# Two-layer trunk with memory attention, pooled mixing, sparse attention, RMS norm

A Trainium2 kernel in Tile, and a series of changes to it. Each change is traced through the code, then its result is given.

The kernel runs 256 tokens through two layers. Each layer projects to queries, gates and values, attends to a memory, adds pooled mixing or three-branch sparse attention, and projects back; a final RMS scaling then writes the output. `project` streams weights through `raw` into `wh` and `wl`, and every `mm3` product is three TensorE matmuls over high and low float32r parts, accumulated in PSUM. Generators queued with `later` hold the attention, transposes and loads, and `pump` runs one step of them after each weight group. All tiles come from tagged pools of fixed buffer counts, and the order between engines follows from the reads and writes of those tiles. A slot passes to the next tile of its tag only after the accesses to the earlier one.

## The inputs

The reference program's inputs, by name, type and shape:

~~~text
x: float32 [1, 256, 2048]
mem: float32 [1, 256, 2048]
positions: int32 [1, 256]
norm_g: float32 [2, 2048]
mem_norm_g: float32 [2, 2048]
w_mem_kv: float32 [2, 2048, 1024]
w_out: float32 [2, 2048, 2048]
a_w_in: float32 [1, 2048, 4096]
a_w_pool: float32 [1, 4, 384, 384]
a_pool_scale: float32 [1, 1536]
b_w_in: float32 [1, 2048, 4132]
kv_norm_g: float32 [2048]
w_kv: float32 [2048, 3072]
cmp_pe: float32 [2, 32, 128]
cmp_w1: float32 [2, 4096, 256]
cmp_w2: float32 [2, 256, 128]
final_g: float32 [2048]
~~~

## The kernel

This version passes the check below.

~~~python
import math
from collections import deque
import numpy as np
import concourse.bass as bass
import concourse.tile as tile
from concourse import mybir
from concourse._compat import with_exitstack
F32 = mybir.dt.float32
F32R = mybir.dt.float32r
BF16 = mybir.dt.bfloat16
I32 = mybir.dt.int32
AF = mybir.ActivationFunctionType
ALU = mybir.AluOpType
AX = mybir.AxisListType
PSUM = bass.MemoryType.PSUM
DRAM = bass.MemoryType.DRAM
P = 128
S = 256
D = 2048
KT = D // P
HD = 128
SCALE = HD ** -0.5
EPS = 1e-6
NEG = -2.0 ** 100
POOL_WINDOWS = (2, 4, 8, 16)
NCMP = 15
MAGIC = 12582912.0
C_BT = 0
BT_W = 144 + 128
C_M1 = C_BT + 4 * BT_W
C_MC = C_M1 + 256
C_RV = C_MC + 32
C_INV = C_RV + 2
C_N = C_INV + 16
def const_array():
    c = np.zeros((P, C_N), np.float32)
    t = np.arange(S)
    for gi, win in enumerate(POOL_WINDOWS):
        s_ = np.arange(S)[:, None]
        b = ((s_ <= t) & (s_ > t - win)) / np.minimum(t + 1, win) - (s_ == t)
        o = C_BT + gi * BT_W
        c[:, o:o + 144] = b[:128, :144]
        c[:, o + 144:o + BT_W] = b[128:, 128:]
    p = np.arange(P)[:, None]
    c[:, C_M1:C_M1 + 256] = np.where(np.arange(256)[None, :] <= p + 128, 0.0, NEG)
    n = np.arange(16)[None, :]
    for a in range(2):
        ok = (n < NCMP) & (16 * n + 31 <= p + 128 * a)
        c[:, C_MC + 16 * a:C_MC + 16 * a + 16] = np.where(ok, 0.0, NEG)
        c[:, C_RV + a] = (p[:, 0] + 128 * a) >= 31
    c[:, C_INV:C_INV + 16] = (500000.0 ** (-np.arange(16, dtype=np.float64) * 2.0 / 32)).astype(np.float32)[None, :]
    return c
def first_array(inputs):
    rows = [np.asarray(inputs[n]).reshape(-1, P) for n in ("mem_norm_g", "norm_g", "kv_norm_g", "a_pool_scale", "cmp_pe")]
    return np.ascontiguousarray(np.concatenate([np.eye(P, dtype=np.float32)] + [r.T for r in rows], axis=1))
@with_exitstack
def tile_trunk(ctx, tc, x, mem, xt, memt, positions, w_mem_kv, w_out, a_w_in, a_w_pool, b_w_in, w_kv, cmp_w1, cmp_w2,
               final_g, first, consts, out):
    nc = tc.nc
    V, A, G, T = nc.vector, nc.scalar, nc.gpsimd, nc.tensor
    def pool(name, bufs, **kw):
        return ctx.enter_context(tc.tile_pool(name=name, bufs=bufs, **kw))
    cp = pool("cp", 1)
    big = pool("big", 2)
    wr = pool("wr", 4)
    wsp = pool("wsp", 4)
    kvp = pool("kvp", 1)
    wk = pool("wk", 2)
    sm = pool("sm", 4)
    pj = pool("pj", 4, space=PSUM)
    ms = pool("ms", 3, space=PSUM)
    ot = pool("ot", 1, space=PSUM)
    dr = pool("dr", 1, space=DRAM)
    def f32(ap):
        return ap.bitcast(F32)
    bg = deque()
    def pump():
        while bg:
            try:
                return next(bg[0])
            except StopIteration:
                bg.popleft()
    def flush(upto=None):
        while bg and (upto is None or upto in bg):
            pump()
    def later(gen):
        bg.append(gen)
        return gen
    def natural():
        return wk.tile([P, 2, 512], F32, name="nat", tag="nat", bufs=3)
    def pst(name):
        return ms.tile([P, 512], F32, name=name, tag="ms")
    def qpair():
        return [wk.tile([P, S], F32R, name=f"q{i}", tag="q", bufs=6) for i in range(2)]
    def split_scaled(hi, lo, src, scale):
        A.activation(hi, src, AF.Copy, scale=scale)
        V.scalar_tensor_tensor(lo, src, scale, f32(hi), op0=ALU.mult, op1=ALU.subtract)
    def split(hi, lo, src):
        A.copy(hi, src)
        V.tensor_tensor(out=lo, in0=src, in1=f32(hi), op=ALU.subtract)
    def mm3(o, s, m, start, stop, **kw):
        T.matmul(o, s[0], m[1], start=start, stop=False, **kw)
        T.matmul(o, s[0], m[0], start=False, stop=False, **kw)
        T.matmul(o, s[1], m[0], start=False, stop=stop, **kw)
    def wload(src, gain=None, dst=None):
        a, n = src.shape[1], src.shape[2]
        raw = wr.tile([P, 1024], F32, name="raw")[:, 0:a * n].rearrange("p (a n) -> p a n", n=n)
        nc.sync.dma_start(raw, src)
        wh, wl = dst or [wsp.tile([P, 1024], F32R, name=z)[:, 0:a * n].rearrange("p (a n) -> p a n", n=n)
                         for z in ("wh", "wl")]
        if gain is None:
            split(wh, wl, raw)
        else:
            for i in range(a):
                split_scaled(wh[:, i, :], wl[:, i, :], raw[:, i, :], gain[:, i:i + 1])
        return wh, wl
    def project(w, c0, nw, xs, gain=None, groups=None, pp=None, done=True, pre=None):
        wv = w.rearrange("(kt p) n -> p kt n", p=P)
        fresh = pp is None
        if fresh:
            pp = [pj.tile([P, 512], F32, name=f"pp{s}", tag="pp")[:, 0:nw] for s in range(2)]
        groups = list(range(KT // 2)) if groups is None else groups
        for i, kg in enumerate(groups):
            if pre:
                pre(kg)
            wt = wload(wv[:, 2 * kg:2 * kg + 2, c0:c0 + nw], gain[:, 2 * kg:2 * kg + 2] if gain is not None else None)
            for a in range(2):
                k = 2 * kg + a
                first = fresh and i == 0 and a == 0
                last = done and i == len(groups) - 1 and a == 1
                for s in range(2):
                    r = slice(s * P, (s + 1) * P)
                    mm3(pp[s], [z[:, r] for z in xs[k]], [z[:, a, :] for z in wt], first, last)
            pump()
        return pp
    def rstd_of(ss, name):
        n = ss.shape[1]
        v = cp.tile([P, n], F32, name=name + "_v")
        V.reduce_sum(v, ss, axis=AX.X)
        V.tensor_scalar(v, v, 1.0 / D, EPS, op0=ALU.mult, op1=ALU.add)
        r = cp.tile([P, n], F32, name=name)
        G.tensor_tensor(out=r, in0=v, in1=mhalf.to_broadcast([P, n]), op=ALU.pow)
        return r
    def big_pair(name):
        h = big.tile([P, KT, S], F32R, name=name + "h", tag="bigh")
        l = big.tile([P, KT, S], F32R, name=name + "l", tag="bigl")
        return [(h[:, k, :], l[:, k, :]) for k in range(KT)]
    def square_sum(src, acc):
        jk = wk.tile([P, 512], BF16, name="sqj", tag="sqj", bufs=1)[:, 0:src.shape[1]]
        A.activation(jk, src, AF.Square, accum_out=acc)
    def two_T(nat, k0, dst, gain=None):
        ps = pst("psT").rearrange("p (a s) -> p a s", s=S)
        n = len(dst)
        for a in range(n):
            for t in range(2):
                T.transpose(ps[:, a, t * P:(t + 1) * P], nat[:, t, (k0 + a) * P:(k0 + a + 1) * P], ident)
        for a in range(n):
            if gain is None:
                split(*dst[a], ps[:, a, :])
            else:
                split_scaled(*dst[a], ps[:, a, :], gain[:, a:a + 1])
    def rows_scaled(pp, r, nw):
        nat = natural()
        for t in range(2):
            A.activation(nat[:, t, 0:nw], pp[t][:, 0:nw], AF.Copy, scale=r[:, t:t + 1])
        return nat
    def silu_gate(pp, r, nw):
        gn = natural()
        for t in range(2):
            A.activation(gn[:, t, 0:nw], pp[t], AF.Silu, scale=r[:, t:t + 1])
        return gn
    def values(pp, r, vv):
        for t in range(2):
            split_scaled(vv[0][:, t, :], vv[1][:, t, :], pp[t], r[:, t:t + 1])
    def keys_T(nat, hi, lo):
        for h0 in (0, 2):
            ps = pst("psH").rearrange("p (a s) -> p a s", s=S)
            for a in range(2):
                for t in range(2):
                    T.transpose(ps[:, a, t * P:(t + 1) * P], nat[:, t, (h0 + a) * P:(h0 + a + 1) * P], ident)
            split(hi[:, h0:h0 + 2], lo[:, h0:h0 + 2], ps.rearrange("p a (t m) -> p a t m", m=P))
            yield
    def q_T(nat, h):
        ps = pst("psQ")[:, 0:S]
        for t in range(2):
            T.transpose(ps[:, t * P:(t + 1) * P], nat[:, t, h * P:(h + 1) * P], ident)
        q = qpair()
        split(q[0], q[1], ps)
        return q
    def gate_T(gn, h):
        ps = pst("psG")[:, 0:S]
        for t in range(2):
            T.transpose(ps[:, t * P:(t + 1) * P], gn[:, t, h * P:(h + 1) * P], ident)
        gt = wk.tile([P, S], F32, name="gt", tag="gt", bufs=4)
        A.copy(gt, ps)
        return gt
    def gated_out(o, gt, yh, yl):
        y = wk.tile([P, S], F32, name="yf", tag="yf", bufs=2)
        V.tensor_tensor(out=y, in0=o, in1=gt, op=ALU.mult)
        A.copy(yh, y)
        G.tensor_tensor(out=yl, in0=y, in1=f32(yh), op=ALU.subtract)
    def mem_attention(qn, gn, kT, vv, ys):
        qs, gt, pms = {}, {}, {}
        def scores(h):
            sc = pst("scm").rearrange("p (t m) -> p t m", m=S)
            for t in range(2):
                r = slice(t * P, (t + 1) * P)
                mm3(sc[:, t, :], [z[:, r] for z in qs[h]], [z[:, h, :] for z in kT], True, True)
            mx = sm.tile([P, 2], F32, name="mmx")
            V.reduce_max(mx, sc, axis=AX.X)
            V.tensor_scalar(mx, mx, -SCALE, None, op0=ALU.mult)
            pm = wk.tile([P, 800], F32, name="pm", tag="pm", bufs=2)[:, 0:512].rearrange("p (t m) -> p t m", m=S)
            su = sm.tile([P, 2], F32, name="msu")
            for t in range(2):
                A.activation(pm[:, t, :], sc[:, t, :], AF.Exp, bias=mx[:, t:t + 1], scale=SCALE,
                             accum_out=su[:, t:t + 1])
            V.reciprocal(su, su)
            for t in range(2):
                V.tensor_scalar(pm[:, t, :], pm[:, t, :], su[:, t:t + 1], None, op0=ALU.mult)
            pms[h] = pm
        def transposed(h):
            ps = pst("ptm").rearrange("p (a s) -> p a s", s=S)
            for m in range(2):
                for t in range(2):
                    T.transpose(ps[:, m, t * P:(t + 1) * P], pms[h][:, t, m * P:(m + 1) * P], ident)
            pt = [wk.tile([P, 2, S], F32R, name=f"pA{i}", tag=f"pA{i}") for i in range(2)]
            split(*pt, ps)
            pms[h] = pt
        def outs(h):
            o = ot.tile([P, 512], F32, name="o_m", tag="ot")[:, 0:S]
            for m in range(2):
                mm3(o, [z[:, m, h * HD:(h + 1) * HD] for z in vv], [z[:, m, :] for z in pms[h]], m == 0, m == 1)
            gated_out(o, gt[h], *ys[h])
        qs[0] = q_T(qn, 0)
        yield
        for i in range(5):
            if i < 4:
                scores(i)
                yield
            if i + 1 < 4:
                qs[i + 1] = q_T(qn, i + 1)
            if i < 4:
                gt[i] = gate_T(gn, i)
                yield
            if i:
                transposed(i - 1)
                yield
                outs(i - 1)
                yield
    fst = cp.tile([P, 128 + 156], F32, name="fst")
    nc.sync.dma_start(fst, first)
    ident, cols = fst[:, 0:128], fst[:, 128:]
    memg = [cols[:, 0:16], cols[:, 16:32]]
    ng = [cols[:, 32:48], cols[:, 48:64]]
    kvg = cols[:, 64:80]
    psc = cols[:, 80:92]
    pecol = [cols[:, 92:124], cols[:, 124:156]]
    cst = cp.tile([P, C_N], F32, name="cst")
    mask1 = cst[:, C_M1:C_M1 + 256]
    mask0 = cst[:, C_M1 + 128:C_M1 + 256]
    invf = cst[:, C_INV:C_INV + 16]
    mhalf = cp.tile([P, 1], F32, name="mhalf")
    G.memset(mhalf, -0.5)
    posi = cp.tile([P, 3], I32, name="posi")
    G.memset(posi, 0)
    wz = wk.tile([P, 512], BF16, name="wz", tag="sqj", bufs=1)
    V.memset(wz, 0.0)
    wo = ot.tile([P, 512], F32, name="wo", tag="ot")
    for i in range(11):
        T.matmul(wo, wz[:, 0:128], wz, start=i == 0, stop=i == 10)
    trig = cp.tile([P, 3, 2, 32], F32, name="trig")
    def rotary_tables():
        nc.sync.dma_start(cst, consts)
        nc.sync.dma_start(posi[:, 0:2], positions.rearrange("o (t p) -> p (o t)", p=P))
        for g in range(4):
            nc.sync.dma_start(posi[16 * g:16 * g + NCMP, 2:3],
                              positions[0, 31:31 + 16 * NCMP - 15:16].rearrange("(n o) -> n o", o=1))
        yield
        yield
        posf = cp.tile([P, 3], F32, name="posf")
        V.tensor_copy(posf, posi)
        ang = wk.tile([P, 48], F32, name="ang", tag="rp1", bufs=1)
        kk = wk.tile([P, 48], F32, name="kk", tag="rp2", bufs=1)
        for a in range(3):
            V.tensor_scalar(ang[:, 16 * a:16 * a + 16], invf, posf[:, a:a + 1], None, op0=ALU.mult)
        V.tensor_scalar(kk, ang, 1.0 / (2 * math.pi), MAGIC, op0=ALU.mult, op1=ALU.add)
        V.tensor_scalar(kk, kk, -MAGIC, None, op0=ALU.add)
        yield
        rem = 2 * math.pi
        for bits in (5, 14, 22, None):
            piece = rem if bits is None else math.floor(rem * 2 ** bits) / 2 ** bits
            rem -= piece
            V.scalar_tensor_tensor(ang, kk, -piece, ang, op0=ALU.mult, op1=ALU.add)
        V.tensor_scalar(ang, ang, 3.1415925, -3.1415925, op0=ALU.min, op1=ALU.max)
        yield
        angv = ang.rearrange("p (a j) -> p a j", j=16)
        sn = cp.tile([P, 3, 16], F32, name="sn")
        A.activation(sn, angv, AF.Sin)
        hs = cp.tile([P, 3, 16], F32, name="hs")
        A.activation(hs, angv, AF.Sin, scale=0.5)
        V.tensor_tensor(out=hs, in0=hs, in1=hs, op=ALU.mult)
        V.tensor_scalar(trig[:, :, 0, 0:16], hs, -2.0, 1.0, op0=ALU.mult, op1=ALU.add)
        V.tensor_scalar(trig[:, :, 0, 16:32], hs, -2.0, 1.0, op0=ALU.mult, op1=ALU.add)
        V.tensor_scalar(trig[:, :, 1, 0:16], sn, -1.0, None, op0=ALU.mult)
        V.tensor_copy(trig[:, :, 1, 16:32], sn)
        yield
    def rope(v, h, a0, na, np_=P):
        cb = trig[:np_, a0:a0 + na, 0, :].unsqueeze(2).to_broadcast([np_, na, h, 32])
        sl = trig[:np_, a0:a0 + na, 1, 0:16].unsqueeze(2).to_broadcast([np_, na, h, 16])
        sh = trig[:np_, a0:a0 + na, 1, 16:32].unsqueeze(2).to_broadcast([np_, na, h, 16])
        t1 = wk.tile([P, 2, 4, 32], F32, name="rp1", tag="rp1", bufs=1)[:np_, 0:na, 0:h, :]
        t2 = wk.tile([P, 2, 4, 32], F32, name="rp2", tag="rp2", bufs=1)[:np_, 0:na, 0:h, :]
        V.tensor_tensor(out=t1, in0=v[:, :, :, 0:32], in1=cb, op=ALU.mult)
        V.tensor_tensor(out=t2[:, :, :, 0:16], in0=v[:, :, :, 16:32], in1=sl, op=ALU.mult)
        V.tensor_tensor(out=t2[:, :, :, 16:32], in0=v[:, :, :, 0:16], in1=sh, op=ALU.mult)
        V.tensor_tensor(out=v[:, :, :, 0:32], in0=t1, in1=t2, op=ALU.add)
    def heads(nat, n):
        return nat[:, :, 0:n * HD].rearrange("p t (h d) -> p t h d", d=HD)
    memT = big_pair("mt")
    mv = mem[0].rearrange("(t p) d -> p t d", p=P)
    mss = cp.tile([P, 2, 4], F32, name="mss")
    def split_T(src, c, n, dst, gain=None):
        rt = natural().rearrange("p t n -> p (t n)")[:, 0:n * S].rearrange("p (k s) -> p k s", s=S)
        nc.sync.dma_start(rt, src[:, c:c + n, :])
        for i in range(n):
            if gain is None:
                split(*dst[c + i], rt[:, i, :])
            else:
                split_scaled(*dst[c + i], rt[:, i, :], gain[:, c + i:c + i + 1])
    def pre_mem(kg):
        if kg in (0, 1):
            split_T(memt, 2 * kg, 2, memT)
        elif kg % 2 == 0:
            split_T(memt, 2 * kg, 4, memT)
    def squares(src, acc):
        for c in range(4):
            xn = natural()
            nc.sync.dma_start(xn, src[:, :, c * 512:(c + 1) * 512])
            yield
            for t in range(2):
                square_sum(xn[:, t, :], acc[:, t, c:c + 1])
            yield
    kT0 = kvp.tile([P, 2, 4, S], F32R, name="ak", tag="ak")
    v0 = kvp.tile([P, 2, 2, 512], F32R, name="av", tag="av")
    kT0, v0 = [kT0[:, i] for i in range(2)], [v0[:, i] for i in range(2)]
    pp = project(w_mem_kv[0], 0, 512, memT, memg[0], pre=pre_mem)
    sq = later(squares(mv, mss))
    p1 = project(w_mem_kv[0], 512, 512, memT, memg[0])
    flush(sq)
    rm = rstd_of(mss, "rm")
    later(keys_T(rows_scaled(pp, rm, 512), *[z.rearrange("p h (t m) -> p h t m", m=P) for z in kT0]))
    x0 = big_pair("x0")
    xv = x[0].rearrange("(t p) d -> p t d", p=P)
    xss = cp.tile([P, 2, 4], F32, name="xss")
    def x_parts():
        for c in range(0, KT, 4):
            split_T(xt, c, 4, x0, ng[0])
            yield
    values(p1, rm, v0)
    later(rotary_tables())
    later(x_parts())
    later(squares(xv, xss))
    kT1 = kvp.tile([P, 2, 4, S], F32R, name="bk", tag="bk")
    v1 = kvp.tile([P, 2, 2, 512], F32R, name="bv", tag="bv")
    kT1, v1 = [kT1[:, i] for i in range(2)], [v1[:, i] for i in range(2)]
    pp = project(w_mem_kv[1], 0, 512, memT, memg[1])
    later(keys_T(rows_scaled(pp, rm, 512), *[z.rearrange("p h (t m) -> p h t m", m=P) for z in kT1]))
    pp = project(w_mem_kv[1], 512, 512, memT, memg[1])
    values(pp, rm, v1)
    flush()
    rx = rstd_of(xss, "rx")
    y0 = big_pair("y0")
    qn = rows_scaled(project(a_w_in[0], 3072, 512, x0), rx, 512)
    gn = silu_gate(project(a_w_in[0], 3584, 512, x0), rx, 512)
    later(mem_attention(qn, gn, kT0, v0, y0[12:]))
    def pooled(g, un, ds_, wps):
        bt = cst[:, C_BT + g * BT_W:C_BT + (g + 1) * BT_W]
        wpv = a_w_pool[0, g].rearrange("(a p) n -> p a n", p=P)
        for c in range(3):
            pool_, tags = (kvp, ("vc0", "vc1")) if c == 2 else (wk, ("pB0", "pB1"))
            dst = [pool_.tile([P, 512], F32R, name=f"wp{i}", tag=tags[i])[:, 0:384]
                   .rearrange("p (a n) -> p a n", n=384) for i in range(2)]
            wps.append(wload(wpv[:, c:c + 1, :], dst=dst))
            ps = pst("pool")[:, 0:S]
            c_ = slice(c * P, (c + 1) * P)
            T.matmul(ps[:, 0:144], un[:, 0, c_], bt[:, 0:144], start=True, stop=False, skip_group_check=True)
            T.matmul(ps[:, 128:256], un[:, 1, c_], bt[:, 144:272], start=False, stop=True, skip_group_check=True)
            d = qpair()
            split(d[0], d[1], ps)
            ds_.append(d)
            yield
    def mixed(g, sg, ds_, wps):
        for t in range(2):
            ps = pst("mix")[:, 0:384]
            r = slice(t * P, (t + 1) * P)
            for c in range(3):
                mm3(ps, [z[:, r] for z in ds_[c]], [z[:, 0, :] for z in wps[c]], c == 0, c == 2)
            V.tensor_tensor(out=sg[:, t, 0:384], in0=ps, in1=sg[:, t, 0:384], op=ALU.mult)
            yield
        for c0, n in ((0, 2), (2, 1)):
            k = 3 * g + c0
            two_T(sg, c0, y0[k:k + n], psc[:, k:k + n])
            yield
    for g in range(4):
        un = rows_scaled(project(a_w_in[0], 384 * g, 384, x0), rx, 384)
        if g == 0:
            flush()
        ds_, wps = [], []
        pl = later(pooled(g, un, ds_, wps))
        sg = silu_gate(project(a_w_in[0], 1536 + 384 * g, 384, x0), rx, 384)
        flush(pl)
        mx_ = later(mixed(g, sg, ds_, wps))
    h1d = dr.tile([S, D], F32, name="h1d")
    h1v = h1d.rearrange("(t p) d -> p t d", p=P)
    ov = out[0].rearrange("(t p) d -> p t d", p=P)
    h1 = big_pair("h1")
    ss1 = cp.tile([P, 2, 4], F32, name="ss1")
    def h1_T(xr, c):
        yield
        for j in range(2):
            k = 4 * c + 2 * j
            two_T(xr, 2 * j, h1[k:k + 2])
            yield
    for c in range(4):
        n_ = slice(c * 512, (c + 1) * 512)
        if c == 0:
            pp = project(w_out[0], 0, 512, y0, groups=[6, 7, 0, 1, 2, 3], done=False)
            flush()
            pp = project(w_out[0], 0, 512, y0, groups=[4, 5], pp=pp)
        else:
            pp = project(w_out[0], c * 512, 512, y0)
        xr = natural()
        nc.sync.dma_start(xr, xv[:, :, n_])
        for t in range(2):
            V.tensor_tensor(out=xr[:, t, :], in0=pp[t], in1=xr[:, t, :], op=ALU.add)
            square_sum(xr[:, t, :], ss1[:, t, c:c + 1])
        nc.gpsimd.dma_start(h1v[:, :, n_], xr)
        later(h1_T(xr, c))
    bw = b_w_in[0]
    pp = project(bw, 3108, 512, h1, ng[1], groups=[0, 1, 2, 3, 4, 5], done=False)
    flush()
    pp = project(bw, 3108, 512, h1, ng[1], groups=[6, 7], pp=pp)
    r1 = rstd_of(ss1, "r1")
    nr1 = cp.tile([P, 2], F32, name="nr1")
    V.tensor_scalar(nr1, r1, -1.0, None, op0=ALU.mult)
    y1 = big_pair("y1")
    qn = rows_scaled(pp, r1, 512)
    gn = silu_gate(project(bw, 3620, 512, h1, ng[1]), r1, 512)
    later(mem_attention(qn, gn, kT1, v1, y1[12:]))
    kcn = kvp.tile([64, 128], F32, name="kcn")
    vs = kvp.tile([P, 2, 2, 512], F32R, name="vs", tag="ak")
    vw = kvp.tile([P, 2, 2, 512], F32R, name="vw", tag="av")
    vs, vw = [vs[:, i] for i in range(2)], [vw[:, i] for i in range(2)]
    vc = [kvp.tile([P, 4, HD], F32R, name=f"vc{i}", tag=f"vc{i}") for i in range(2)]
    def compress(idx, nat):
        zs = [kvp.tile([P, 32, 4, 16], F32R, name=f"z{i}", tag=("bk", "bv")[i]) for i in range(2)]
        pe = pecol[idx]
        for g in range(4):
            z = wk.tile([P, 800], F32, name="z", tag="pm", bufs=2)[:, 0:512].rearrange("p (l n) -> p l n", n=16)
            ps = pst("psC")[:, 0:S]
            for t in range(2):
                T.transpose(ps[:, t * P:(t + 1) * P], nat[:, t, g * P:(g + 1) * P], ident)
            G.memset(z[:, 16:32, 15:16], 0.0)
            pv = ps.rearrange("p (n l) -> p l n", l=16)
            V.tensor_tensor(out=z[:, 0:16, :], in0=pv, in1=pe[:, 0:16].unsqueeze(2).to_broadcast([P, 16, 16]), op=ALU.add)
            V.tensor_tensor(out=z[:, 16:32, 0:15], in0=pv[:, :, 1:16],
                            in1=pe[:, 16:32].unsqueeze(2).to_broadcast([P, 16, 15]), op=ALU.add)
            split(zs[0][:, :, g, :], zs[1][:, :, g, :], z)
            yield
        yield
        w1 = cmp_w1[idx].rearrange("(l p) n -> p l n", p=P)
        hp = ot.tile([P, 512], F32, name="hp", tag="ot")[0:64, 0:256]
        for lg in range(8):
            wt = wload(w1[:, 4 * lg:4 * lg + 4, :])
            for a in range(4):
                l = 4 * lg + a
                mm3(hp, [z[:, l, :, :] for z in zs], [z[:, a, :] for z in wt], l == 0, l == 31)
            yield
        hn = wk.tile([64, 256], F32, name="hn", tag="pm", bufs=2)
        A.activation(hn, hp, AF.Silu)
        yield
        ps = pst("hT")[:, 0:128].rearrange("p (a n) -> p a n", n=64)
        for a in range(2):
            T.transpose(ps[:, a, :], hn[:, a * P:(a + 1) * P], ident[:64, :64])
        hh = [z[:, 0:128].rearrange("p (a n) -> p a n", n=64) for z in qpair()]
        split(*hh, ps)
        w2 = wload(cmp_w2[idx].rearrange("(a p) n -> p a n", p=P))
        yield
        if idx == 0:
            o = ot.tile([P, 512], F32, name="kco", tag="ot")[0:64, 0:128]
            for a in range(2):
                mm3(o, [z[:, a, :] for z in hh], [z[:, a, :] for z in w2], a == 0, a == 1)
            V.tensor_copy(kcn, o)
            rope(kcn.unsqueeze(1).unsqueeze(1), 1, 2, 1, 64)
        else:
            o = ot.tile([P, 512], F32, name="vco", tag="ot")[0:16, :].rearrange("p (g d) -> p g d", d=HD)
            for g in range(4):
                n_ = slice(16 * g, 16 * g + 16)
                for a in range(2):
                    mm3(o[:, g, :], [z[:, a, n_] for z in hh], [z[:, a, :] for z in w2], a == 0, a == 1)
            split(vc[0][0:16], vc[1][0:16], o)
        yield
    kcr = rows_scaled(project(w_kv, 0, 512, h1, kvg), r1, 512)
    pp = project(w_kv, 512, 512, h1, kvg)
    flush()
    later(compress(0, kcr))
    vcn = rows_scaled(pp, r1, 512)
    values(project(w_kv, 1536, 512, h1, kvg), r1, vs)
    later(compress(1, vcn))
    values(project(w_kv, 2560, 512, h1, kvg), r1, vw)
    ksn = rows_scaled(project(w_kv, 1024, 512, h1, kvg), r1, 512)
    rope(heads(ksn, 4), 4, 0, 2)
    flush()
    kn = [kvp.tile([P, 4, 528], F32R, name=f"kn{i}", tag=("bk", "bv")[i]) for i in range(2)]
    def cmp_keys():
        ps = pst("kcT")[:, 0:64]
        T.transpose(ps, kcn, ident[:64, :64])
        split(*[z[:, :, 0:16] for z in kn], ps.rearrange("p (g n) -> p g n", n=16))
        yield
    def keys_of(off):
        return [z[:, :, 16:528].rearrange("p g (t b m) -> p g t b m", b=2, m=128)[:, :, :, off, :] for z in kn]
    later(cmp_keys())
    later(keys_T(ksn, *keys_of(0)))
    kwn = rows_scaled(project(w_kv, 2048, 512, h1, kvg), r1, 512)
    rope(heads(kwn, 4), 4, 0, 2)
    later(keys_T(kwn, *keys_of(1)))
    gates = cp.tile([P, 2, 36], F32, name="gates")
    def nsa_heads():
        qs, gt, pms = {}, {}, {}
        def scores(g, h):
            q0, q1 = [z[:, 0:P] for z in qs[g, h]], [z[:, P:S] for z in qs[g, h]]
            pm = wk.tile([P, 800], F32, name="pm", tag="pm", bufs=2)
            s0, s1 = pst("sc0"), pst("sc1")
            mm3(s0[:, 0:272], q0, [z[:, g, 0:272] for z in kn], True, True)
            mm3(s0[:, 272:400], q1, [z[:, g, 400:528] for z in kn], True, True)
            mm3(s1[:, 0:400], q1, [z[:, g, 0:400] for z in kn], True, True)
            mx = sm.tile([P, 2, 3], F32, name="nmx")
            su = sm.tile([P, 2, 3], F32, name="nsu")
            half = sm.tile([P, 1], F32, name="half")
            low = -3.0e38
            def masked(o, n, src, mk, start, acc):
                dst = pm[:, o:o + n]
                if len(src.shape) == 3:
                    dst, mk = [z.rearrange("p (a m) -> p a m", m=128) for z in (dst, mk)]
                V.tensor_tensor_reduce(dst, src, mk, 1.0, start, ALU.add, ALU.max, acc)
            masked(0, 16, s0[:, 0:16], cst[:, C_MC:C_MC + 16], low, mx[:, 0, 0:1])
            masked(16, 128, s0[:, 16:144], mask0, low, mx[:, 0, 1:2])
            masked(144, 128, s0[:, 144:272], mask0, low, mx[:, 0, 2:3])
            masked(672, 128, s0[:, 272:400], mask0, low, half)
            masked(272, 16, s1[:, 0:16], cst[:, C_MC + 16:C_MC + 32], low, mx[:, 1, 0:1])
            masked(288, 256, s1[:, 16:400].rearrange("p (a m) -> p a m", m=128)[:, ::2, :], mask1, low, mx[:, 1, 1:2])
            masked(544, 128, s1[:, 144:272], mask1[:, 0:128], half, mx[:, 1, 2:3])
            segs = [(0, 16, 0, 0), (16, 128, 0, 1), (144, 128, 0, 2), (272, 16, 1, 0), (288, 256, 1, 1), (544, 256, 1, 2)]
            V.tensor_scalar(mx, mx, -SCALE, None, op0=ALU.mult)
            for o, n, t, b in segs:
                A.activation(pm[:, o:o + n], pm[:, o:o + n], AF.Exp, bias=mx[:, t, b:b + 1], scale=SCALE,
                             accum_out=su[:, t, b:b + 1])
            cf = sm.tile([P, 2, 3], F32, name="ncf")
            V.reciprocal(cf, su)
            hd = 3 * g + h
            V.tensor_tensor(out=cf, in0=cf, in1=gates[:, :, 3 * hd:3 * hd + 3], op=ALU.mult)
            for o, n, t, b in segs:
                V.tensor_scalar(pm[:, o:o + n], pm[:, o:o + n], cf[:, t, b:b + 1], None, op0=ALU.mult)
            pms[g, h] = pm
        def transposed(g, h):
            pm = pms[g, h]
            pa = pst("ptA").rearrange("p (a s) -> p a s", s=S)
            for a in range(2):
                T.transpose(pa[:, a, 0:P], pm[:, 16 + 128 * a:144 + 128 * a], ident)
                T.transpose(pa[:, a, P:S], pm[:, 288 + 256 * a:416 + 256 * a], ident)
            pA = [wk.tile([P, 2, S], F32R, name=f"pA{i}", tag=f"pA{i}") for i in range(2)]
            split(*pA, pa)
            pb = pst("ptB")
            for a in range(2):
                T.transpose(pb[:, a * P:(a + 1) * P], pm[:, 416 + 256 * a:544 + 256 * a], ident)
                T.transpose(pb[0:16, 256 + a * P:256 + (a + 1) * P], pm[:, 272 * a:272 * a + 16], ident)
            pB = [wk.tile([P, 512], F32R, name=f"pB{i}", tag=f"pB{i}") for i in range(2)]
            split(*[z[0:16, 256:512] for z in pB], pb[0:16, 256:512])
            split(*[z[:, 0:256] for z in pB], pb[:, 0:256])
            pms[g, h] = pA, pB
        def outs(g, h):
            pA, pB = pms.pop((g, h))
            hd = 3 * g + h
            o = ot.tile([P, 512], F32, name="o_n", tag="ot")[:, 0:S]
            d_ = slice(g * HD, (g + 1) * HD)
            kw = dict(skip_group_check=True)
            mm3(o, [z[:, 0, d_] for z in vs], [z[:, 0, :] for z in pA], True, False, **kw)
            mm3(o, [z[:, 0, d_] for z in vw], [z[:, 1, :] for z in pA], False, False, **kw)
            mm3(o[:, P:S], [z[:, 1, d_] for z in vs], [z[:, 0:128] for z in pB], False, False, **kw)
            mm3(o[:, P:S], [z[:, 1, d_] for z in vw], [z[:, 128:256] for z in pB], False, False, **kw)
            mm3(o, [z[0:16, g, :] for z in vc], [z[0:16, 256:512] for z in pB], False, True, **kw)
            gated_out(o, gt.pop((g, h)), *y1[hd])
        todo = [(g, h) for g in (3, 0, 1, 2) for h in range(3)]
        def ready(i, what):
            while i < len(todo) and todo[i][0] not in what:
                yield
        yield from ready(0, qns)
        qs[todo[0]] = q_T(qns[todo[0][0]], todo[0][1])
        yield
        for i in range(len(todo) + 1):
            last = i >= len(todo) - 3
            if i < len(todo):
                scores(*todo[i])
                yield
            if i + 1 < len(todo):
                yield from ready(i + 1, qns)
                qs[todo[i + 1]] = q_T(qns[todo[i + 1][0]], todo[i + 1][1])
            yield
            if i:
                j = i - 1
                transposed(*todo[j])
                if not last:
                    yield
                yield from ready(j, gns)
                gt[todo[j]] = gate_T(gns[todo[j][0]], todo[j][1])
                yield
                outs(*todo[j])
                done.append(todo[j])
                yield
    qns, gns, done = {}, {}, []
    def project_q(g):
        pq = project(bw, 384 * g, 420 if g == 3 else 384, h1, ng[1])
        if g == 3:
            for t in range(2):
                A.activation(gates[:, t, :], pq[t][:, 384:420], AF.Exp, scale=nr1[:, t:t + 1])
            V.tensor_scalar(gates, gates, 1.0, None, op0=ALU.add)
            V.reciprocal(gates, gates)
            for t in range(2):
                gc = gates[:, t, :].rearrange("p (h b) -> p h b", b=3)[:, :, 0]
                V.tensor_scalar(gc, gc, cst[:, C_RV + t:C_RV + t + 1], None, op0=ALU.mult)
        qn = rows_scaled(pq, r1, 384)
        rope(heads(qn, 3), 3, 0, 2)
        qns[g] = qn
    def project_gate(g):
        gns[g] = silu_gate(project(bw, 1572 + 384 * g, 384, h1, ng[1]), r1, 384)
    for g in (3, 0, 1, 2):
        project_q(g)
        if g == 3:
            later(nsa_heads())
        project_gate(g)
    fgv = final_g.rearrange("(o n) -> o n", o=1)
    ss2 = cp.tile([P, 2, 8], F32, name="ss2")
    V.memset(ss2, 0.0)
    hg = [kvp.tile([P, D], F32, name=f"hg{t}", tag=("ak", "av")[t]) for t in range(2)]
    early, mid, rest = [6, 7, 5, 0], [1, 2], [4, 3]
    def heads_done(n):
        while len(done) < n:
            pump()
    def residual(n_):
        xr = natural()
        nc.sync.dma_start(xr[:, :, 0:n_.stop - n_.start], h1v[:, :, n_])
        fgb = wk.tile([P, 512], F32, name="fgb", tag="pm", bufs=2)[:, 0:n_.stop - n_.start]
        nc.sync.dma_start(fgb, fgv[:, n_].to_broadcast([P, n_.stop - n_.start]))
        return xr, fgb
    def finish(pp_, xr, fgb, n_, t, part):
        w_ = n_.stop - n_.start
        V.tensor_tensor(out=xr[:, t, 0:w_], in0=pp_, in1=xr[:, t, 0:w_], op=ALU.add)
        square_sum(xr[:, t, 0:w_], ss2[:, t, part:part + 1])
        V.tensor_tensor(out=hg[t][:, n_], in0=xr[:, t, 0:w_], in1=fgb, op=ALU.mult)
    def store(t):
        r2 = rstd_of(ss2[:, t:t + 1, :], f"r2_{t}")
        for i, (o, n) in enumerate(((0, 512), (1280, 384), (512, 768), (1664, 384))):
            z = hg[t][:, o:o + n]
            if i % 2:
                A.activation(z, z, AF.Copy, scale=r2)
            else:
                V.tensor_scalar(z, z, r2, None, op0=ALU.mult)
            (nc.scalar if i % 2 else nc.sync).dma_start(ov[:, t, o:o + n], z)
    cn = [slice(512 * c, 512 * c + 512) for c in range(3)] + [slice(1536, 1792), slice(1792, 2048)]
    heads_done(6)
    p0 = project(w_out[1], 0, 512, y1, groups=early, done=False)
    p1 = project(w_out[1], 512, 512, y1, groups=early, done=False)
    heads_done(9)
    p0 = project(w_out[1], 0, 512, y1, groups=mid, pp=p0, done=False)
    p1 = project(w_out[1], 512, 512, y1, groups=mid, pp=p1, done=False)
    flush()
    p0 = project(w_out[1], 0, 512, y1, groups=rest, pp=p0)
    z0 = residual(cn[0])
    for t in range(2):
        finish(p0[t], *z0, cn[0], t, 0)
    p1 = project(w_out[1], 512, 512, y1, groups=rest, pp=p1)
    z1 = residual(cn[1])
    for t in range(2):
        finish(p1[t], *z1, cn[1], t, 1)
    lw = [big.tile([P, KT, 256], F32R, name=f"lw{i}", tag=("bigh", "bigl")[i]) for i in range(2)]
    wv = w_out[1].rearrange("(kt p) n -> p kt n", p=P)
    def last_weights():
        for kq in range(4):
            k_ = slice(4 * kq, 4 * kq + 4)
            wload(wv[:, k_, cn[4]], dst=[z[:, k_, :] for z in lw])
            yield
            yield
    later(last_weights())
    p2 = project(w_out[1], 1024, 512, y1)
    z2 = residual(cn[2])
    for t in range(2):
        finish(p2[t], *z2, cn[2], t, 2)
    p3 = project(w_out[1], 1536, 256, y1)
    z3, z4 = residual(cn[3]), None
    flush()
    for t in range(2):
        finish(p3[t], *z3, cn[3], t, 3)
    z4 = residual(cn[4])
    for t in range(2):
        p4 = pj.tile([P, 512], F32, name="p4", tag="pp")[:, 0:256]
        r = slice(t * P, (t + 1) * P)
        for k in range(KT):
            mm3(p4, [z[:, r] for z in y1[k]], [z[:, k, :] for z in lw], k == 0, k == KT - 1)
        finish(p4, *z4, cn[4], t, 4)
        store(t)
_INS = ['x', 'mem', 'positions', 'w_mem_kv', 'w_out', 'a_w_in', 'a_w_pool', 'b_w_in', 'w_kv', 'cmp_w1', 'cmp_w2',
        'final_g']
_OUTS = [((1, 256, 2048), 'float32')]
def kernel(**inputs):
    import concourse.bacc as _bacc
    from concourse.bass_utils import run_bass_kernel_spmd as _run
    nc = _bacc.Bacc("TRN2", target_bir_lowering=False, num_devices=1)
    arrays, args = {}, []
    arrs = [(n, np.ascontiguousarray(inputs[n])) for n in _INS]
    for n in ("x", "mem"):
        arrs.append((n + "t", np.ascontiguousarray(inputs[n][0].T.reshape(KT, P, S).transpose(1, 0, 2))))
    arrs = arrs[:2] + arrs[-2:] + arrs[2:-2]
    arrs += [("first", first_array(inputs)), ("consts", const_array())]
    for name, a in arrs:
        arrays[f"in_{name}_dram"] = a
        args.append(nc.dram_tensor(f"in_{name}_dram", a.shape, mybir.dt.from_np(a.dtype), kind="ExternalInput").ap())
    for i, (shape, dtype) in enumerate(_OUTS):
        dt = mybir.dt.from_np(np.dtype(dtype))
        args.append(nc.dram_tensor(f"out_{i}_dram", shape, dt, kind="ExternalOutput").ap())
    with tile.TileContext(nc, schedule_with_timeline_sim=True) as tc:
        tile_trunk(tc, *args)
    r = _run(nc, [arrays], core_ids=[0])
    got = tuple(r.results[0][f"out_{i}_dram"] for i in range(len(_OUTS)))
    return got[0]
~~~

## The check

Each version is built for the chip and then run in the instruction-level simulator with its race detector on. The run must end, and the outputs must be finite and agree with the reference within bounds. A version can fail by a data race (a PSUM bank conflict among them), a semaphore race, a deadlock, NaN or inf, wrong values, a read of memory that it has not written, or a refusal by the build. The simulator fills memory that was never written with NaN and refuses most reads of bytes that still belong to an earlier tile. Tile gives a tile its slot at its first write; tiles of one tag take their slots in the order in which the code first writes them, while other ready work may be reordered; a deadlock over slots is found when the kernel is built.

## Change 1, to the kernel above

~~~diff
--- before.py
+++ after.py
@@ -91,7 +91,7 @@
     def pst(name):
         return ms.tile([P, 512], F32, name=name, tag="ms")
     def qpair():
-        return [wk.tile([P, S], F32R, name=f"q{i}", tag="q", bufs=6) for i in range(2)]
+        return [wk.tile([P, S], F32R, name=f"q{i}", tag="q", bufs=4) for i in range(2)]
     def split_scaled(hi, lo, src, scale):
         A.activation(hi, src, AF.Copy, scale=scale)
         V.scalar_tensor_tensor(lo, src, scale, f32(hi), op0=ALU.mult, op1=ALU.subtract)
@@ -102,10 +102,12 @@
         T.matmul(o, s[0], m[1], start=start, stop=False, **kw)
         T.matmul(o, s[0], m[0], start=False, stop=False, **kw)
         T.matmul(o, s[1], m[0], start=False, stop=stop, **kw)
-    def wload(src, gain=None, dst=None):
+    def wload(src, gain=None, dst=None, parts=1):
         a, n = src.shape[1], src.shape[2]
         raw = wr.tile([P, 1024], F32, name="raw")[:, 0:a * n].rearrange("p (a n) -> p a n", n=n)
-        nc.sync.dma_start(raw, src)
+        for i in range(parts):
+            i_ = slice(i * a // parts, (i + 1) * a // parts)
+            nc.sync.dma_start(raw[:, i_, :], src[:, i_, :])
         wh, wl = dst or [wsp.tile([P, 1024], F32R, name=z)[:, 0:a * n].rearrange("p (a n) -> p a n", n=n)
                          for z in ("wh", "wl")]
         if gain is None:
@@ -191,7 +193,7 @@
         ps = pst("psG")[:, 0:S]
         for t in range(2):
             T.transpose(ps[:, t * P:(t + 1) * P], gn[:, t, h * P:(h + 1) * P], ident)
-        gt = wk.tile([P, S], F32, name="gt", tag="gt", bufs=4)
+        gt = wk.tile([P, S], F32, name="gt", tag="gt", bufs=5)
         A.copy(gt, ps)
         return gt
     def gated_out(o, gt, yh, yl):
@@ -200,7 +202,12 @@
         A.copy(yh, y)
         G.tensor_tensor(out=yl, in0=y, in1=f32(yh), op=ALU.subtract)
     def mem_attention(qn, gn, kT, vv, ys):
-        qs, gt, pms = {}, {}, {}
+        qs, gt = [], []
+        for h in range(4):
+            qs.append(q_T(qn, h))
+            if h % 2:
+                yield
+        pms = {}
         def scores(h):
             sc = pst("scm").rearrange("p (t m) -> p t m", m=S)
             for t in range(2):
@@ -231,22 +238,22 @@
             for m in range(2):
                 mm3(o, [z[:, m, h * HD:(h + 1) * HD] for z in vv], [z[:, m, :] for z in pms[h]], m == 0, m == 1)
             gated_out(o, gt[h], *ys[h])
-        qs[0] = q_T(qn, 0)
-        yield
-        for i in range(5):
-            if i < 4:
-                scores(i)
-                yield
-            if i + 1 < 4:
-                qs[i + 1] = q_T(qn, i + 1)
-            if i < 4:
-                gt[i] = gate_T(gn, i)
-                yield
-            if i:
-                transposed(i - 1)
-                yield
-                outs(i - 1)
-                yield
+        scores(0)
+        gt.append(gate_T(gn, 0))
+        yield
+        scores(1)
+        gt.append(gate_T(gn, 1))
+        yield
+        gt.append(gate_T(gn, 2))
+        gt.append(gate_T(gn, 3))
+        yield
+        for h in range(4):
+            transposed(h)
+            yield
+            outs(h)
+            if h + 2 < 4:
+                scores(h + 2)
+            yield
     fst = cp.tile([P, 128 + 156], F32, name="fst")
     nc.sync.dma_start(fst, first)
     ident, cols = fst[:, 0:128], fst[:, 128:]
@@ -334,7 +341,7 @@
             split_T(memt, 2 * kg, 4, memT)
     def squares(src, acc):
         for c in range(4):
-            xn = natural()
+            xn = wk.tile([P, 2, 512], F32, name="sqn", tag="sqn", bufs=1)
             nc.sync.dma_start(xn, src[:, :, c * 512:(c + 1) * 512])
             yield
             for t in range(2):
@@ -482,7 +489,7 @@
         ps = pst("hT")[:, 0:128].rearrange("p (a n) -> p a n", n=64)
         for a in range(2):
             T.transpose(ps[:, a, :], hn[:, a * P:(a + 1) * P], ident[:64, :64])
-        hh = [z[:, 0:128].rearrange("p (a n) -> p a n", n=64) for z in qpair()]
+        hh = [wk.tile([P, 2, 64], F32R, name=f"hh{i}", tag=f"hh{i}", bufs=1) for i in range(2)]
         split(*hh, ps)
         w2 = wload(cmp_w2[idx].rearrange("(a p) n -> p a n", p=P))
         yield
~~~

The change cuts the "q" tag to four buffers, raises "gt" to five, gives `squares` and `hh` their own tiles, adds a `parts` argument to `wload`, and makes `mem_attention` call `q_T` for all heads before `scores(0)`. Two things are to be checked: whether every "q" tile can obtain a slot in the order `mem_attention` writes them, and whether all SBUF pools together fit in a partition.

`mem_attention` now calls `q_T` four times before `scores(0)`, so eight "q" tiles are first written in sequence against four slots. Heads 0 and 1 fill them. The `psQ` tiles of heads 2 and 3 then hold two of the three "ms" slots until their `split` can write. Those of heads 0 and 1 are freed by their own splits, so `scores(0)` gets the third. Its `mm3` calls read only pair 0 and `kT`, are ready, and release pair 0 to head 2; `scores(1)` does the same for head 3. No circle closes in `mem_attention`.

Per partition, `wk` holds "nat" 12 KB, "q" 4, "sqj" 1, "gt" 5, "yf" 2, "pm" 6.25, "pA0"/"pA1" 8, "pB0"/"pB1" 8, "rp1"/"rp2" 2, "sqn" 4 and "hh0"/"hh1" 1: 53.25 KB. The Trainium skill ("SBUF — State Buffer") leaves 208 of 224 KB after the descriptor scratch. The pools opened earlier take `cp` 8.6, `big` 64, `wr` 16, `wsp` 32 and `kvp` 37, together 157.6 KB. At most 50.4 KB remains, so `wk` does not fit.

Verdict: the build refuses it.

Result: the version was refused by the build.

~~~text
ValueError: Not enough space for pool "wk" with 53.25 kb per partition, max_allocated=0 in MemoryType.SB. There was 50.25 kb per partition left
  Pool allocated at kernel.py:62
  line 738, in kernel: tile_trunk(tc, *args)
~~~

## Change 2, to the kernel above

~~~diff
--- before.py
+++ after.py
@@ -91,7 +91,7 @@
     def pst(name):
         return ms.tile([P, 512], F32, name=name, tag="ms")
     def qpair():
-        return [wk.tile([P, S], F32R, name=f"q{i}", tag="q", bufs=6) for i in range(2)]
+        return [wk.tile([P, S], F32R, name=f"q{i}", tag="q", bufs=8) for i in range(2)]
     def split_scaled(hi, lo, src, scale):
         A.activation(hi, src, AF.Copy, scale=scale)
         V.scalar_tensor_tensor(lo, src, scale, f32(hi), op0=ALU.mult, op1=ALU.subtract)
~~~

The change raises the buffer count of the "q" tag in `qpair` from six to eight and leaves every user of those tiles as it was. Two things are to be checked: whether the SBUF pools, with the larger "q" allocation in `wk`, fit in a partition, and whether each "q" slot is reused only after the last read of the pair that held it.

Each "q" tile is `[P, S]` in F32R, 256 × 4 bytes or 1 KB per partition, so eight buffers take 8 KB. The other tags of `wk` are "nat" 3 × 4 = 12 KB, "sqj" 1, "gt" 4, "yf" 2, "pm" 2 × 3.125 = 6.25, "pA0"/"pA1" 8, "pB0"/"pB1" 8 and "rp1"/"rp2" 2. The pool comes to 51.25 KB.

The Trainium skill ("SBUF — State Buffer") gives 224 KB per partition less 16 KB of DMA-descriptor scratch, which is 208 KB. Before `wk`, `cp` takes 8.6 KB, `big` four 16 KB tiles or 64, `wr` 16, `wsp` 32 and `kvp` 37. These sum to 157.6 KB and leave at most 50.4 KB. `wk` exceeds that, and the build has no room to place it.

Slot reuse itself is in order. `pooled` writes three pairs that `mixed` reads, and `nsa_heads` keeps two pairs at most. A new pair's first write, in `split`, gets its slot only after the `mm3` reads of the earlier holder. Size alone stops this version.

Verdict: the build refuses it.

Result: the version was refused by the build.

~~~text
ValueError: Not enough space for pool "wk" with 51.25 kb per partition, max_allocated=0 in MemoryType.SB. There was 50.25 kb per partition left
  Pool allocated at kernel.py:62
  line 731, in kernel: tile_trunk(tc, *args)
~~~

## Change 3, to the kernel above

~~~diff
--- before.py
+++ after.py
@@ -191,7 +191,7 @@
         ps = pst("psG")[:, 0:S]
         for t in range(2):
             T.transpose(ps[:, t * P:(t + 1) * P], gn[:, t, h * P:(h + 1) * P], ident)
-        gt = wk.tile([P, S], F32, name="gt", tag="gt", bufs=4)
+        gt = wk.tile([P, S], F32, name="gt", tag="gt", bufs=5)
         A.copy(gt, ps)
         return gt
     def gated_out(o, gt, yh, yl):
~~~

The change raises the buffer count of the "gt" tag in `gate_T` from four to five and alters nothing else. Two things are to be checked: whether each `gt` tile keeps its slot until `gated_out` has read it, in both `mem_attention` and `nsa_heads`, and whether the SBUF pools, with the added "gt" buffer in `wk`, fit in a partition.

`gate_T` writes a `gt` tile with `A.copy(gt, ps)`, and its one reader is `V.tensor_tensor(out=y, in0=o, in1=gt, op=ALU.mult)` in `gated_out`. In `mem_attention` the gate of head `i` is written before `outs(i - 1)`, so two are live; in `nsa_heads` `gt.pop((g, h))` follows its own `gate_T`. A later gate takes over that slot only after that read, so five slots hold every live tile.

A `gt` tile is 1 KB per partition. `wk` becomes "nat" 12 KB, "q" 6, "sqj" 1, "gt" 5, "yf" 2, "pm" 6.25, "pA0"/"pA1" 8, "pB0"/"pB1" 8 and "rp1"/"rp2" 2: 50.25 KB. Of the 208 KB that the Trainium skill ("SBUF — State Buffer") calls usable, `cp` 8.6, `big` 64, `wr` 16, `wsp` 32 and `kvp` 37 leave at most 50.4 KB. `wk` itself goes in, with at most 160 bytes over.

`sm` is placed next. Its six tags `mmx`, `msu`, `nmx`, `nsu`, `half` and `ncf` take four 32-byte buffers each, 768 bytes. That exceeds what is left, and `sm` cannot be placed.

Verdict: the build refuses it.

Result: the version was refused by the build.

~~~text
ValueError: Not enough space for pool "sm" with 0.75 kb per partition, max_allocated=0 in MemoryType.SB. There was 0 kb per partition left
  Pool allocated at kernel.py:62
  line 731, in kernel: tile_trunk(tc, *args)
~~~

## Change 4, to the kernel above

~~~diff
--- before.py
+++ after.py
@@ -63,7 +63,7 @@
     cp = pool("cp", 1)
     big = pool("big", 2)
     wr = pool("wr", 4)
-    wsp = pool("wsp", 4)
+    wsp = pool("wsp", 3)
     kvp = pool("kvp", 1)
     wk = pool("wk", 2)
     sm = pool("sm", 4)
@@ -91,7 +91,7 @@
     def pst(name):
         return ms.tile([P, 512], F32, name=name, tag="ms")
     def qpair():
-        return [wk.tile([P, S], F32R, name=f"q{i}", tag="q", bufs=6) for i in range(2)]
+        return [wk.tile([P, S], F32R, name=f"q{i}", tag="q", bufs=8) for i in range(2)]
     def split_scaled(hi, lo, src, scale):
         A.activation(hi, src, AF.Copy, scale=scale)
         V.scalar_tensor_tensor(lo, src, scale, f32(hi), op0=ALU.mult, op1=ALU.subtract)
@@ -191,7 +191,7 @@
         ps = pst("psG")[:, 0:S]
         for t in range(2):
             T.transpose(ps[:, t * P:(t + 1) * P], gn[:, t, h * P:(h + 1) * P], ident)
-        gt = wk.tile([P, S], F32, name="gt", tag="gt", bufs=4)
+        gt = wk.tile([P, S], F32, name="gt", tag="gt", bufs=5)
         A.copy(gt, ps)
         return gt
     def gated_out(o, gt, yh, yl):
@@ -200,7 +200,12 @@
         A.copy(yh, y)
         G.tensor_tensor(out=yl, in0=y, in1=f32(yh), op=ALU.subtract)
     def mem_attention(qn, gn, kT, vv, ys):
-        qs, gt, pms = {}, {}, {}
+        qs, gt = [], []
+        for h in range(4):
+            qs.append(q_T(qn, h))
+            if h % 2:
+                yield
+        pms = {}
         def scores(h):
             sc = pst("scm").rearrange("p (t m) -> p t m", m=S)
             for t in range(2):
@@ -231,22 +236,22 @@
             for m in range(2):
                 mm3(o, [z[:, m, h * HD:(h + 1) * HD] for z in vv], [z[:, m, :] for z in pms[h]], m == 0, m == 1)
             gated_out(o, gt[h], *ys[h])
-        qs[0] = q_T(qn, 0)
-        yield
-        for i in range(5):
-            if i < 4:
-                scores(i)
-                yield
-            if i + 1 < 4:
-                qs[i + 1] = q_T(qn, i + 1)
-            if i < 4:
-                gt[i] = gate_T(gn, i)
-                yield
-            if i:
-                transposed(i - 1)
-                yield
-                outs(i - 1)
-                yield
+        scores(0)
+        gt.append(gate_T(gn, 0))
+        yield
+        scores(1)
+        gt.append(gate_T(gn, 1))
+        yield
+        gt.append(gate_T(gn, 2))
+        gt.append(gate_T(gn, 3))
+        yield
+        for h in range(4):
+            transposed(h)
+            yield
+            outs(h)
+            if h + 2 < 4:
+                scores(h + 2)
+            yield
     fst = cp.tile([P, 128 + 156], F32, name="fst")
     nc.sync.dma_start(fst, first)
     ident, cols = fst[:, 0:128], fst[:, 128:]
@@ -334,7 +339,7 @@
             split_T(memt, 2 * kg, 4, memT)
     def squares(src, acc):
         for c in range(4):
-            xn = natural()
+            xn = wk.tile([P, 2, 512], F32, name="sqn", tag="sqn", bufs=1)
             nc.sync.dma_start(xn, src[:, :, c * 512:(c + 1) * 512])
             yield
             for t in range(2):
@@ -482,7 +487,7 @@
         ps = pst("hT")[:, 0:128].rearrange("p (a n) -> p a n", n=64)
         for a in range(2):
             T.transpose(ps[:, a, :], hn[:, a * P:(a + 1) * P], ident[:64, :64])
-        hh = [z[:, 0:128].rearrange("p (a n) -> p a n", n=64) for z in qpair()]
+        hh = [wk.tile([P, 2, 64], F32R, name=f"hh{i}", tag=f"hh{i}", bufs=1) for i in range(2)]
         split(*hh, ps)
         w2 = wload(cmp_w2[idx].rearrange("(a p) n -> p a n", p=P))
         yield
~~~

The change sets `wsp` to three buffers, "q" to eight and "gt" to five, gives `squares` and `hh` their own tiles, and reorders `mem_attention` so every `q_T` precedes `scores(0)`. Two things are to be checked: whether the SBUF pools with these counts fit in a partition, and whether the "q", "gt", "pm" and "ms" tiles of the reordered `mem_attention` can all obtain slots in write order.

`wsp` has two tags, `wh` and `wl`, of 4 KB per buffer, so going from four buffers to three frees 8 KB per partition. In `wk`, two more "q" buffers add 2 KB, one more "gt" adds 1, "sqn" adds 4, and "hh0" and "hh1" add 0.5 each. The additions are 8 KB, so the pools sum to exactly what they did in the version it starts from, which fits. Three `wsp` buffers suffice because `project` reads each pair in its own group, and `compress` keeps only `w2` across a `yield`.

The four `q_T` calls write eight "q" tiles into eight slots. Four gates go into five "gt" slots and are read by `outs(h)`. `scores(0)` and `scores(1)` fill both "pm" slots; `transposed(0)` releases one before `scores(2)` writes, and `transposed(1)` one before `scores(3)`. The two buffers of each "pA" tag are freed by `outs(h)` before `transposed(h + 2)`.

Each "ms" tile is read out into one of these tags straight after its writes, so three slots turn over. Every freeing read, those of "sqn" by `square_sum` and of "hh0"/"hh1" by `mm3` included, precedes in the code the write that needs the slot.

Verdict: it passes the check.

Result: the version passed the check.

## Change 5, to the kernel above

~~~diff
--- before.py
+++ after.py
@@ -334,7 +334,7 @@
             split_T(memt, 2 * kg, 4, memT)
     def squares(src, acc):
         for c in range(4):
-            xn = natural()
+            xn = wk.tile([P, 2, 512], F32, name="sqn", tag="sqn", bufs=1)
             nc.sync.dma_start(xn, src[:, :, c * 512:(c + 1) * 512])
             yield
             for t in range(2):
~~~

The change makes `squares` load each chunk into a tile of its own single-buffer tag "sqn" instead of a tile from `natural`. Two things are to be checked: whether each load into "sqn" comes after both `square_sum` reads of the previous chunk, and whether the SBUF pools, with "sqn" added to `wk` beside the three "nat" buffers, fit in a partition.

Each pass of `squares` has a load into `xn`, a `yield`, two `square_sum` calls that read `xn[:, t, :]` on ScalarE, and another `yield`. The next pass's `nc.sync.dma_start` is the first write of a new "sqn" tile, and with one buffer it gets the slot only after both reads of the old tile. The reads need only "sqj" and `acc`, neither of which waits for the next chunk. `flush(sq)` finishes the memory chunks before the second `squares` is queued. The order holds.

The new tile is `[P, 2, 512]` in F32, 4 KB per partition. `natural` keeps "nat" at three buffers, 12 KB, so nothing is given back. With "q" 6 KB, "sqj" 1, "gt" 4, "yf" 2, "pm" 6.25, "pA0"/"pA1" 8, "pB0"/"pB1" 8, "rp1"/"rp2" 2 and "sqn" 4, `wk` needs 53.25 KB. The pools before it take `cp` 8.6, `big` 64, `wr` 16, `wsp` 32 and `kvp` 37, or 157.6 KB of the 208 KB usable. At most 50.4 KB remains, and `wk` cannot be placed.

Verdict: the build refuses it.

Result: the version was refused by the build.

~~~text
ValueError: Not enough space for pool "wk" with 53.25 kb per partition, max_allocated=0 in MemoryType.SB. There was 50.25 kb per partition left
  Pool allocated at kernel.py:62
  line 731, in kernel: tile_trunk(tc, *args)
~~~
